# A change to a kernel

A Trainium2 kernel in Tile. Each change is traced through the code before it is run; then its result is given, and at the end why.

## The inputs

From the reference program:

~~~python
D_MODEL = 1024
BATCH = 1
SEQ = 1024
DEPTH = 1
HEAD_DIM = 64
SSM_WIDTH = 3 * D_MODEL // 8
FFT_WIDTH = D_MODEL // 4
ATT_WIDTH = D_MODEL - SSM_WIDTH - FFT_WIDTH
SSM_GROUP = 16
SSM_GROUPS = SSM_WIDTH // SSM_GROUP
SSM_STATE = 64
FFT_HEADS = FFT_WIDTH // HEAD_DIM
N_Q_HEADS = ATT_WIDTH // HEAD_DIM
N_KV_HEADS = 2
GQA_GROUP = N_Q_HEADS // N_KV_HEADS
KV_WIDTH = N_KV_HEADS * HEAD_DIM
IN_WIDTH = SSM_WIDTH + FFT_WIDTH + ATT_WIDTH + 2 * KV_WIDTH
WINDOW = 128
BLOCK = 128
KV_SPAN = 3 * BLOCK
D_FF = ((8 * D_MODEL // 3 + 255) // 256) * 256
DT_MIN = 1e-3
DT_MAX = 1e-1
RMS_EPS = 1e-6
NEG_INF = -1e30
PLE_DIM = 256
A_Q_HEADS = 8
A_KV_HEADS = 2
A_GROUP = A_Q_HEADS // A_KV_HEADS
A_WINDOW = 128
B_HEADS = 8
B_PATTERNS = ((128, 1), (512, 4), (2048, 16))
N_HEADS_TOTAL = A_Q_HEADS + B_HEADS
A_Q = A_Q_HEADS * HEAD_DIM
A_KV = A_KV_HEADS * HEAD_DIM
B_W = B_HEADS * HEAD_DIM
D_IN = A_Q + 2 * A_KV + 3 * B_W
D_MIX = A_Q + B_W
D_FF_2 = 2816
NUM_BUCKETS = 32
def setup_inputs(seed=0):
    out = dict(first_inputs(seed))
    for name, value in second_inputs(seed + 1).items():
        if name != "x":
            out[name + "_2"] = value
    return out
def setup_inputs(seed=0):
    import zlib
    import numpy as np
    out = dict(_drawn_inputs(seed))
    spreads = {}
    factors = {'b_ada': 2.981,
     'lam_re': 64.0,
     'log_dt': 24.352,
     'conv_b': 8.0,
     'ffn1_post_g_2': 3.534,
     'sinks_2': 8.0,
     'ffn2_pre_g_2': 3.091,
     'ffn2_post_g_2': 4.49,
     'ple_pre_g_2': 23.616,
     'lam_im': 8.0,
     'b_re': 8.0,
     'b_im': 8.0,
     'c_re': 8.0,
     'c_im': 8.0,
     'ple_post_g_2': 3.883}
    for name, (base, spread) in spreads.items():
        noise = np.random.default_rng([zlib.crc32(name.encode()), seed]).standard_normal(out[name].shape)
        drawn = base * np.exp(spread * noise) if base else spread * noise
        out[name] = __import__('jax').numpy.asarray(drawn.astype(out[name].dtype))
    for name, factor in factors.items():
        out[name] = (out[name] * factor).astype(out[name].dtype)
    return out
~~~

## The kernel

This version passes the check below. Parts that the changes do not touch are left out, as marked.

~~~python
import numpy as np
import concourse.bass as bass
import concourse.tile as tile
from concourse import mybir
F32 = mybir.dt.float32
F32R = mybir.dt.float32r
I32 = mybir.dt.int32
AF = mybir.ActivationFunctionType
OP = mybir.AluOpType
PSUM = bass.MemoryType.PSUM
DRAM = bass.MemoryType.DRAM
P = 128
D = 1024
NT = 8
# ... lines 15 to 18 left out
class Core:
    def __init__(self, tc, ctx, ident, wbufs=4):
# ... lines 21 to 23 left out
        self.ps = ctx.enter_context(tc.tile_pool(name="ps", bufs=1, space=PSUM))
        self.dr = ctx.enter_context(tc.tile_pool(name="dr", bufs=1, space=DRAM))
        for name, n, bufs in (("ss", 1, 4), ("rs_a", 1, 4), ("rs_i", 1, 4), ("rs_t", 1, 4), ("st0", 48, 2), ("st1", 48, 2)):
            self.g.tile([P, n], I32 if name == "rs_i" else F32, name=name, tag=name, bufs=bufs)
        self.A = [self.g.tile([P, 2, 24], F32, name=f"A{i}") for i in range(2)]
        self.taps = self.g.tile([P, 4, 44], F32, name="taps")
# ... lines 30 to 41 left out
    def raw(self, shape):
        t = self.g.tile([P, D], F32, name="raw", tag="raw", bufs=3)
        n = int(np.prod(shape[1:]))
        v = t[:, :n]
        if len(shape) == 3:
            v = v.rearrange("p (a b) -> p a b", a=shape[1])
        return v
    def split(self, hi, lo, src, eng=None):
        self.nc.scalar.activation(hi, src, AF.Copy)
        (eng or self.nc.vector).tensor_tensor(lo, src, f(hi), op=OP.subtract)
    def load_up(self, w, c0, eng=None):
        nc = self.nc
        r = self.raw([P, 8, P])
        nc.sync.dma_start(r, w[:, c0:c0 + P].rearrange("(k p) n -> p k n", p=P))
        hi = self.g.tile([P, 8, P], F32R, name="wh", tag="wh", bufs=self.wbufs)
        lo = self.g.tile([P, 8, P], F32R, name="wl", tag="wl", bufs=self.wbufs)
        self.split(hi, lo, r, eng)
        return hi, lo
    def wide(self, pool=None, n=0):
        if pool is None:
            return tuple(self.g.tile([P, D], F32R, name=t, tag=t, bufs=self.wbufs) for t in ("wh", "wl"))
        return tuple(pool.tile([P, D], F32R, name=f"{t}{n}") for t in ("wideh", "widel"))
    def load_row(self, pool, ap, mul=1.0):
        t = self.rows.pop(0) if self.rows else pool.tile([P, D], F32, name="row", tag="row", bufs=self.nrows)
        self.nc.sync.dma_start(t, ap.partition_broadcast(P))
        if mul is not None:
            self.nc.vector.tensor_scalar(t, t, mul * RS, None, op0=OP.mult)
        return t
    def hT_tiles(self):
        return [(self.g.tile([P, 8, 512], F32R, name="hh", tag="hh", bufs=2),
                 self.g.tile([P, 8, 512], F32R, name="hl", tag="hl", bufs=2)) for _ in range(2)]
    def mm(self):
        return self.ps.tile([P, 512], F32, name="mm", tag="mm", bufs=6)
    def mm3(self, out, a, b, start=True, stop=True):
        mm = self.nc.tensor.matmul
        mm(out, a[0], b[0], start=start, stop=False)
        mm(out, a[0], b[1], start=False, stop=False)
        mm(out, a[1], b[0], start=False, stop=stop)
    def up(self, out, w, hT, quarter=None):
        c = slice(0, 512) if quarter is None else slice(256 * (quarter % 2), 256 * (quarter % 2) + 256)
        for k in range(8):
            self.mm3(out[:, c], (w[0][:, k], w[1][:, k]), (hT[0][:, k, c], hT[1][:, k, c]), k == 0, k == 7)
    def quarters(self, ws, hT, h):
        ps = [self.mm() for _ in ws]
        for q in (2 * h, 2 * h + 1):
            while self.pend and self.pend[0][0] < 2 * q + 2:
                self.flush(0, 1)
            for p, w in zip(ps, ws):
# ... lines 90 to 92 left out
    def rstd(self, ss):
# ... lines 94 to 99 left out
        t = self.g.tile([P, 1], F32, name="rs_t", tag="rs_t", bufs=4)
        for c in (3.0, 12.0, 768.0):
            v.scalar_tensor_tensor(t, y, s, y, op0=OP.mult, op1=OP.mult)
            v.scalar_tensor_tensor(y, t, c, y, op0=OP.subtract, op1=OP.mult)
        return y
    def tmp(self, pool):
        return pool.tile([P, D], F32, name="tmp", tag=self.tmptag, bufs=self.tmps)
    def places(self, pool, tag, n):
        self.tmptag, self.tmps = tag, n
    def count(self):
        self.counted += 1
        return self.counted
    def meansq(self, x, junk):
        ss = self.g.tile([P, 1], F32, name="ss", tag="ss", bufs=4)
        self.nc.scalar.activation(junk, x, AF.Square, scale=1.0 / 32.0, accum_out=ss)
        return ss
    def scaled(self, y, row):
        ss = self.meansq(y, self.junk)
        self.nc.gpsimd.tensor_tensor(y, y, row, op=OP.mult)
        return self.rstd(ss)
    def norm(self, h, x, row, shift=None):
        ss = self.meansq(x, self.junk)
        if shift is None:
            self.nc.vector.scalar_tensor_tensor(h, x, self.rstd(ss), row, op0=OP.mult, op1=OP.mult)
        else:
            self.nc.gpsimd.tensor_tensor(h, x, row, op=OP.mult)
            self.nc.vector.scalar_tensor_tensor(h, h, self.rstd(ss), shift, op0=OP.mult, op1=OP.add)
    def close(self):
        if self.tail is not None:
            self.tail()
        self.tail = None
    def later(self, i, f):
        self.pend.append((i, f))
    def flush(self, keep=0, most=99):
        while len(self.pend) > keep and most > 0:
            self.pend.pop(0)[1]()
            most -= 1
    def transpose_in(self, h, hT, i):
        nc = self.nc
        hi, lo = hT[i // 4]
        c = slice((i % 4) * P, (i % 4) * P + P)
        for q in range(2):
            tp = self.ps.tile([P, 4, P], F32, name="tp", tag="tp", bufs=2)
            for k in range(4):
                nc.tensor.transpose(tp[:, k], h[:, (4 * q + k) * P:(4 * q + k + 1) * P], self.ident)
# ... lines 145 to 153 stand in the diff
            return fp.tile([P] + shape, dt, name="S", tag="S", bufs=3)
        sums = [big([2, 4, 512], F32R) for _ in range(3)]
        state = {}
        def conv_half(U, p, m, h, edge):
            c0 = h * 512
            w = [taps[:, a, m:m + 1] for a in range(4)]
            nc.scalar.activation(U[:, c0:c0 + 512], p, AF.Identity, bias=w[3], scale=w[1])
            v.scalar_tensor_tensor(U[:, c0 + 1:c0 + 512], p[:, :511], w[0], U[:, c0 + 1:c0 + 512], op0=OP.mult, op1=OP.add)
            v.scalar_tensor_tensor(U[:, c0:c0 + 511], p[:, 1:], w[2], U[:, c0:c0 + 511], op0=OP.mult, op1=OP.add)
            if h == 0:
                v.tensor_copy(edge, p[:, 511:512])
            else:
                v.scalar_tensor_tensor(U[:, 512:513], edge, w[0], U[:, 512:513], op0=OP.mult, op1=OP.add)
                v.scalar_tensor_tensor(U[:, 511:512], p[:, 0:1], w[2], U[:, 511:512], op0=OP.mult, op1=OP.add)
        def piece(j, part, h, p):
            st = state.setdefault(j, {"left": 4})
            st["left"] -= 1
            c = slice(h * 512, h * 512 + 512)
            if taps is not None:
                if part not in st:
                    st[part] = b4()
                    st[part, "e"] = fp.tile([P, 1], F32, name="edge", tag="edge", bufs=4)
                conv_half(st[part], p, j + part * nff, h, st[part, "e"])
                if not st["left"]:
                    s = st[0]
                    nc.scalar.activation(s, s, AF.Gelu_apprx_tanh)
                    v.tensor_tensor(s, s, st[1], op=OP.mult)
            else:
                if "s" not in st:
                    st["s"] = b4()
                s = st["s"]
                if part == 0:
                    nc.scalar.activation(s[:, c], p, AF.Silu)
                else:
                    v.tensor_tensor(s[:, c], s[:, c], p, op=OP.mult)
            if not st["left"]:
                nc.sync.dma_start(hidden[j], s)
        jobs = ((0, 0), (0, 1), (1, 0), (1, 1))
        ws = [k.load_up(w_gu, (j + part * nff) * P) for j, part in jobs]
        for h in range(2):
            for x, ps in zip(jobs, k.quarters(ws, hT, h)):
                piece(*x, h, ps)
        (h0, l0), (h1, l1) = hT
        up, dn = slice(0, 4), slice(4, 8)
        A11, A12, A22, S4 = (h0[:, up], l0[:, up]), (h0[:, dn], l0[:, dn]), (h1[:, dn], l1[:, dn]), (h1[:, up], l1[:, up])
        S1, S2, S3 = [(t[:, 0], t[:, 1]) for t in sums]
        for a in range(0, 4, 2):
            c = slice(a, a + 2)
            x21, x22, x11, x12 = xs = [b4().rearrange("p (a b) -> p a b", a=2) for _ in range(4)]
            for x, (hi, lo) in zip(xs, (S4, A22, A11, A12)):
                pool.tensor_tensor(x, f(hi[:, c]), f(lo[:, c]), op=OP.add)
            v.tensor_tensor(x22, x21, x22, op=OP.add)
            v.tensor_tensor(x21, x11, x21, op=OP.subtract)
            v.tensor_tensor(x11, x22, x11, op=OP.subtract)
            v.tensor_tensor(x12, x12, x11, op=OP.subtract)
            for x, (hi, lo) in ((x22, S1), (x11, S2), (x21, S3), (x12, S4)):
                k.split(hi[:, c], lo[:, c], x)
        def weights(j):
            rg, rv = k.raw([P, 8, P]), k.raw([P, 8, P])
            nc.sync.dma_start(rg, w_gu[:, j * P:j * P + P].rearrange("(k p) n -> p k n", p=P))
            nc.sync.dma_start(rv, w_gu[:, (j + nff) * P:(j + nff) * P + P].rearrange("(k p) n -> p k n", p=P))
            T = b4().rearrange("p (k n) -> p k n", k=8)
            pool.tensor_tensor(T[:, up], rv[:, up], rg[:, up], op=OP.subtract)
            W1 = [w.rearrange("p (k n) -> p k n", k=8) for w in k.wide()]
            k.split(*W1, rg)
            pool.tensor_tensor(T[:, dn], rv[:, dn], T[:, up], op=OP.subtract)
            pool.tensor_tensor(rv[:, up], rv[:, dn], rv[:, up], op=OP.subtract)
            W2 = [w.rearrange("p (k n) -> p k n", k=8) for w in k.wide()]
            k.split(*W2, T)
            W3 = [w.rearrange("p (k n) -> p k n", k=8) for w in k.wide()]
            k.split(*W3, rv)
            pool.tensor_tensor(T[:, up], rg[:, dn], T[:, dn], op=OP.subtract)
            t4 = b4(F32R).rearrange("p (a k n) -> p a k n", a=2, k=4)
            k.split(t4[:, 0], t4[:, 1], T[:, up])
            both = lambda W, c: (W[0][:, c], W[1][:, c])
            return dict(B11=both(W1, up), B21=both(W1, dn), T1=both(W2, up), T2=both(W2, dn), T3=both(W3, up),
                        B22=both(W3, dn), T4=(t4[:, 0], t4[:, 1]))
        def prod(ps, w, x, start):
            for a in range(4):
                for n, (y, z) in enumerate(((0, 0), (0, 1), (1, 0))):
                    nc.tensor.matmul(ps, w[y][:, a], x[z][:, a], start=start and a == 0 and n == 0, stop=a == 3 and n == 2,
                                     skip_group_check=True)
        lo, hi = slice(0, 512), slice(512, 1024)
        def finish_tile(j, A, w, s, V):
            prod(A, w["T4"], A22, False)
            if taps is None:
                nc.scalar.activation(s[:, hi], A, AF.Silu)
                v.tensor_tensor(s[:, hi], s[:, hi], V[:, hi], op=OP.mult)
            else:
                nc.scalar.activation(s[:, hi], A, AF.Copy)
                us = []
                for m, z in ((j, s), (j + nff, V)):
                    u = b4()
                    t = [taps[:, a, m:m + 1] for a in range(4)]
                    nc.scalar.activation(u, z, AF.Identity, bias=t[3], scale=t[1])
                    v.scalar_tensor_tensor(u[:, 1:], z[:, :D - 1], t[0], u[:, 1:], op0=OP.mult, op1=OP.add)
                    v.scalar_tensor_tensor(u[:, :D - 1], z[:, 1:], t[2], u[:, :D - 1], op0=OP.mult, op1=OP.add)
                    us.append(u)
                s = us[0]
# ... lines 253 to 258 stand in the diff
            A, B, C = k.mm(), None, None
            X = b4()
            prod(A, w["B11"], A11, True)
            nc.scalar.activation(X[:, lo], A, AF.Copy)
            if prev is not None:
                finish_tile(*prev)
            s, V = b4(), b4()
            B = k.mm()
            prod(B, w["B21"], A12, True)
            v.tensor_tensor(s[:, lo], B, X[:, lo], op=OP.add)
            if taps is None:
                nc.scalar.activation(s[:, lo], s[:, lo], AF.Silu)
            C = k.mm()
            prod(C, w["T1"], S1, True)
# ... lines 273 to 278 stand in the diff
                v.tensor_tensor(s[:, lo], s[:, lo], V[:, lo], op=OP.mult)
            prod(A, w["T3"], S3, False)
            v.tensor_tensor(V[:, hi], A, X[:, hi], op=OP.add)
            prev = (j, A, w, s, V)
        finish_tile(*prev)
        ys = [big([4, D], F32) for _ in range(2)]
        yacc = [ys[i // 4][:, i % 4] for i in range(NT)]
        def load(j):
            r = k.raw([P, D])
            nc.sync.dma_start(r, hidden[j])
            h = b4(F32R), b4(F32R)
            k.split(*h, r)
            r = k.raw([P, D])
            nc.sync.dma_start(r, w_down[j * P:(j + 1) * P, :])
            w = k.wide()
            k.split(*w, r)
            return h + w
        def down(ready, first, last):
            for i in range(NT):
                t = slice(i * P, i * P + P)
                for n in range(2):
                    c = slice(n * 512, n * 512 + 512)
                    po = k.mm()
                    for a, (hh, hl, wh, wl) in enumerate(ready):
                        k.mm3(po, (hh[:, t], hl[:, t]), (wh[:, c], wl[:, c]), a == 0, a == len(ready) - 1)
                    if first:
                        nc.scalar.activation(yacc[i][:, c], po, AF.Copy)
                    else:
                        v.tensor_tensor(yacc[i][:, c], yacc[i][:, c], po, op=OP.add)
                if last:
# ... lines 309 to 322 stand in the diff
        k.rows = []
def strip(k, pool, dram, width, n, bufs):
    t = pool.tile([P, n], F32, name=f"strip{n}", tag=f"strip{n}", bufs=bufs)
    k.nc.sync.dma_start(t, bass.AP(tensor=dram.tensor, offset=dram.offset + P - 1, ap=[[width - 1, P], [1, n]]))
    return t
class Filler:
    def __init__(self):
        self.jobs = []
        self.unit = -1
    def add(self, gen):
        self.jobs.append(gen)
        return gen
    def step(self):
        try:
            return next(self.jobs[0])
        except StopIteration:
            self.jobs.pop(0)
            return 0.0
    def fill(self, us, last):
        while us > 0 and last in self.jobs:
            us -= self.step()
    def finish(self, gen=None):
        while self.jobs and (gen is None or gen in self.jobs):
            self.step()
class Heads:
    def __init__(self, k, pool):
        self.k, self.pool, self.rest = k, pool, None
    def split_k(self, ps, h, KS, b=None):
        nc = self.k.nc
        c = slice(h * 512, h * 512 + 512)
        for s, a, o in ((0, slice(0, 64), slice(64, 128)), (1, slice(64, 128), slice(0, 64))):
            if b is None:
                nc.scalar.activation(KS[s][a, c], ps[a], AF.Copy)
                nc.vector.tensor_tensor(KS[s][o, c], ps[a], f(KS[s][a, c]), op=OP.subtract)
            else:
                nc.scalar.activation(KS[s][a, c], ps[a], AF.Identity, bias=b[a])
                nc.vector.scalar_tensor_tensor(KS[s][o, c], ps[a], b[a], f(KS[s][a, c]), op0=OP.add, op1=OP.subtract)
    def split_q(self, ps, b=None, copy=None):
        nc = self.k.nc
        H = self.pool.tile([P, 2, 512], F32R, name="qh", tag="qh", bufs=2)
        L = self.pool.tile([P, 2, 512], F32R, name="ql", tag="ql", bufs=2)
        for s, a, o in ((0, slice(0, 64), slice(64, 128)), (1, slice(64, 128), slice(0, 64))):
            for d in (a, o) if copy is None else (a,):
                if b is None:
                    nc.scalar.activation(H[d, s], ps[a], AF.Copy)
                else:
                    nc.scalar.activation(H[d, s], ps[a], AF.Identity, bias=b[a])
            for d in (a, o) if copy is None else (a,):
                if b is None:
                    nc.vector.tensor_tensor(L[d, s], ps[a], f(H[a, s]), op=OP.subtract)
                else:
                    nc.vector.scalar_tensor_tensor(L[d, s], ps[a], b[a], f(H[a, s]), op0=OP.add, op1=OP.subtract)
            if copy is not None:
                copy.tensor_copy(H[o, s], f(H[a, s]))
                copy.tensor_copy(L[o, s], f(L[a, s]))
        return H, L
    def k_tiles(self, tag, bufs):
        return [self.pool.tile([P, D], F32R, name=tag, tag=tag, bufs=bufs) for _ in range(2)]
    def v_half(self, ps, h, V, b=None):
        k, nc = self.k, self.k.nc
        t = self.pool.tile([P, 512], F32, name="vt", tag="vt", bufs=1)
        if b is None:
            nc.scalar.activation(t, ps, AF.Copy)
        else:
            nc.scalar.activation(t, ps, AF.Identity, bias=b)
        tp = k.ps.tile([P, 4, P], F32, name="tp", tag="tp", bufs=2)
        for a in range(4):
            nc.tensor.transpose(tp[:, a], t[:, a * P:(a + 1) * P], k.ident)
        nc.vector.tensor_copy(V[:, 4 * h:4 * h + 4], tp)
    def scores(self, i, Q, K, tiles, strips, off, eng, sink=None, width=1024):
# ... lines 393 to 395 left out
        q = slice((i % 4) * P, (i % 4) * P + P)
# ... lines 397 to 399 left out
        for s in range(2):
            St = pool.tile([P, width], F32, name="S", tag="S", bufs=6)
            S.append(St)
            init = 3.0e38 if sink is None else sink[:, s:s + 1]
            if sink is not None:
                eng[s].tensor_copy(St[:, n:n + 1], sink[:, s:s + 1])
            for c0 in range(0, n, 512):
# ... lines 407 to 410 left out
                p = k.mm()
# ... lines 412 to 416 left out
        ne = n + (sink is not None)
# ... lines 418 to 423 left out
    def output(self, i, S, V, vcol, tiles, done):
        k, nc, pool = self.k, self.k.nc, self.pool
        q = slice((i % 4) * P, (i % 4) * P + P)
        if i % 4 == 0:
            self.po = k.mm()
        po = self.po
        nt = len(tiles)
        def turn(b0):
            nb = min(2, nt - b0)
            tp = k.ps.tile([P, 4, P], F32, name="tp", tag="tp", bufs=2)
            for b in range(nb):
                for s in range(2):
                    nc.tensor.transpose(tp[:, 2 * b + s], S[s][:, (b0 + b) * P:(b0 + b + 1) * P], k.ident)
            PT = pool.tile([P, 4, P], F32, name="PT", tag="PT", bufs=3)
            if (b0 // 2) % 2 == 0:
                nc.scalar.activation(PT[:, :2 * nb], tp[:, :2 * nb], AF.Copy)
            else:
                nc.vector.tensor_copy(PT[:, :2 * nb], tp[:, :2 * nb])
            return b0, nb, PT
        def product(b0, nb, PT):
            for b in range(nb):
                j = b0 + b
                for s in range(2):
                    nc.tensor.matmul(po[s * 64:s * 64 + 64, q], V[:, tiles[j], vcol[s]:vcol[s] + 64], PT[:, 2 * b + s],
                                     start=j == 0, stop=j == nt - 1)
        prev = None
        for b0 in range(0, nt, 2):
            t = turn(b0)
            if prev is None:
# ... lines 453 to 456 left out
        def close():
            product(*prev)
            if i % 4 == 3:
                done(i // 4, po)
        self.rest = close
    def close(self):
        if self.rest is not None:
            self.rest()
        self.rest = None
class Mixture:
    def __init__(self, k, name):
        self.k = k
        self.d = [k.dr.tile([8, P, D], F32, name=f"{name}{a}") for a in range(2)]
    def put(self, pool, kt, h, src):
        c = slice(h * 512, h * 512 + 512)
        t = [pool.tile([P, 512], F32R, name=f"mix{a}", tag=f"mix{a}", bufs=2) for a in range(2)]
        self.k.split(t[0], t[1], src)
# ... lines 474 to 479 left out
WA, WB = 384, 1152
# ... lines 481 to 484 left out
def bias_tables(k, bp, tabs, rel_bias, onehot_a, mask_a, onehot_b, mask_b):
# ... lines 486 to 489 left out
    for a, (oh, mk) in enumerate(((onehot_a, mask_a), (onehot_b, mask_b))):
        tabs.append(k.dr.tile([8, P, (WA, WB)[a]], F32, name=f"tab{a}"))
        row = k.dr.tile([8, (WA, WB)[a]], F32, name=f"tabrow{a}")
        rows.append(row)
        for c0 in range(0, (WA, WB)[a], 384):
# ... lines 495 to 498 left out
            yield
            p = k.mm()
# ... lines 501 to 503 left out
            nc.sync.dma_start(row[:, c0:c0 + 384], m)
    yield
    for a in range(2):
        for h in range(8):
            nc.sync.dma_start(tabs[a][h], rows[a][h].partition_broadcast(P))
            yield
def attention2(k, hT, w_in, b_in, tabA, tabB, sinks, more):
    nc = k.nc
    with k.tc.tile_pool(name="att", bufs=1) as ap:
        H = Heads(k, ap)
# ... lines 514 to 521 left out
        first = {}
        def half(w, h, c0):
            if (c0, h) in first:
                p = first[c0, h]
            else:
                p = k.mm()
                for kk in range(8):
                    k.mm3(p, (w[0][:, kk], w[1][:, kk]), (hT[h][0][:, kk], hT[h][1][:, kk]), kk == 0, kk == 7)
                    yield 0.65, None
            yield 0.0, p
        def keys(name, c0):
            K = H.k_tiles("ks", 4)
            b = bc[:, c0 // P:c0 // P + 1]
            w = loaded.pop(c0, None) or k.load_up(w_in, c0)
            for h in range(2):
                for t, p in half(w, h, c0):
                    if p is not None:
                        H.split_k(p, h, K, b)
                    yield t
            res[name] = K
        def queries(p, h, c0):
            if not h:
                res["w", p] = loaded.pop(c0, None) or k.load_up(w_in, c0)
            for t, ps in half(res["w", p], h, c0):
                if ps is not None:
                    while F.unit < 8 * p - 5 + 4 * h:
                        yield GATE
                    res["q", p, h] = H.split_q(ps, bc[:, c0 // P:c0 // P + 1])
                yield t
        def values(name, c0):
            V = ap.tile([P, 8, P], F32, name="v", tag="v", bufs=2)
            b = bc[:, c0 // P:c0 // P + 1]
            w = loaded.pop(c0, None) or k.load_up(w_in, c0)
            for h in range(2):
                for t, p in half(w, h, c0):
                    if p is not None:
                        H.v_half(p, h, V, b)
                    yield t
            res[name] = V
        need, vals = [], []
        for p in range(4):
            F.add(keys(("k", p), 1280 + p * P))
            q0 = F.add(queries(p, 0, 768 + p * P))
            vals.append(F.add(values(("v", p), 1792 + p * P)))
            need.append((q0, F.add(queries(p, 1, 768 + p * P))))
        F.add(keys("ka", 512))
        vals += [F.add(values("va", 640))] * 4
        for p in range(4, 8):
            q0 = F.add(queries(p, 0, (p - 4) * P))
            need.append((q0, F.add(queries(p, 1, (p - 4) * P))))
# ... lines 572 to 577 left out
        def flush(n):
            while len(pend) > n:
                pend.pop(0)()
        cs = (1280, 768, 1792)
        loaded = {c: k.load_up(w_in, c) for c in cs}
        for h in range(2):
            for c, ps in zip(cs, k.quarters([loaded[c] for c in cs], hT, h)):
                first[c, h] = ps
        k.flush()
        mT = None
        for p in range(8):
# ... lines 589 to 596 left out
            if p == 7:
                F.finish()
                flush(0)
                H.close()
                mT = k.hT_tiles()
                mix.get(mT, slice(4, 8))
                mix.get(mT, slice(0, 3))
            def done(h, po, kt=kt, p=p):
                if p == 7:
                    k.split(mT[h][0][:, kt], mT[h][1][:, kt], po)
                else:
                    mix.put(ap, kt, h, po)
            for i in range(8):
# ... lines 610 to 612 left out
                if p < 4:
                    tiles, off, sink = list(range(i + 1)), 896 - i * P, None
                else:
                    tiles, off, sink = ([i - 1, i], 0, sk[:, 2 * p - 8:2 * p - 6]) if i else ([0], P, sk[:, 2 * p - 8:2 * p - 6])
                S = H.scores(i, Q, K, tiles, st, off, (nc.vector, nc.vector), sink)
# ... lines 618 to 623 left out
                def out(i=i, S=S, p=p, vc=vc, tiles=tiles, done=done):
                    F.finish(vals[p])
                    H.output(i, S, res["v", p] if p < 4 else res["va"], vc, tiles, done)
                pend.append(out)
        M.finish()
        flush(0)
        H.close()
    return mT
def project(k, mT, w, order, prep, finish, nrows):
# ... lines 633 to 635 left out
    with k.tc.tile_pool(name="proj", bufs=1) as pp:
# ... lines 637 to 639 left out
        for kt in order:
            r = k.raw([P, D])
# ... lines 642 to 644 left out
            k.split(wh, wl, r)
            ws[kt] = (wh, wl)
        for i in range(NT):
            t = slice((i % 4) * P, (i % 4) * P + P)
            hi, lo = mT[i // 4]
            y = k.tmp(pp)
            po = [k.mm(), k.mm()]
            for a, kt in enumerate(order):
                for n in range(2):
                    c = slice(n * 512, n * 512 + 512)
                    k.mm3(po[n], (hi[:, kt, t], lo[:, kt, t]), (ws[kt][0][:, c], ws[kt][1][:, c]),
                          a == 0, a == len(order) - 1)
            for n in range(2):
                c = slice(n * 512, n * 512 + 512)
                if bias is None:
                    nc.scalar.activation(y[:, c], po[n], AF.Copy)
                else:
                    nc.vector.tensor_tensor(y[:, c], po[n], bias[:, c], op=OP.add)
# ... lines 663 to 686 left out
def cmul(eng, out, a, b, t, neg_imag=False):
# ... lines 688 to 690 left out
    tt(out[0], t[0], t[1], op=OP.subtract)
    tt(t[0], a[0], b[1], op=OP.mult)
    tt(t[1], a[1], b[0], op=OP.mult)
    if neg_imag:
        eng.scalar_tensor_tensor(out[1], t[0], -1.0, t[1], op0=OP.mult, op1=OP.subtract)
# ... lines 696 to 702 left out
def exp_of(v, new, x):
    c, kf, r, p = new(), new(), new(), new()
    v.tensor_scalar(c, x, -87.0, 88.0, op0=OP.max, op1=OP.min)
    v.tensor_scalar(kf, c, 1.4426950408889634, MAGIC, op0=OP.mult, op1=OP.add)
    v.tensor_scalar(kf, kf, MAGIC, None, op0=OP.subtract)
# ... lines 708 to 710 left out
    i = new(I32)
# ... lines 712 to 715 left out
def sincos_of(v, new, z):
    kf, r, h2, s, c = new(), new(), new(), new(), new()
    v.tensor_scalar(kf, z, 0.15915494309189535, MAGIC, op0=OP.mult, op1=OP.add)
    v.tensor_scalar(kf, kf, MAGIC, None, op0=OP.subtract)
# ... lines 720 to 732 left out
class SSM:
    def __init__(self, k):
        self.k = k
        self.A = k.A
        self.uD = k.dr.tile([3 * P, 8, P], F32, name="uD")
        self.yD = k.dr.tile([3 * P, 8, P], F32, name="yD")
        self.LD = k.dr.tile([NG, 16, 15 * 16], F32, name="LD")
        self.XD = k.dr.tile([2, P, NG * P], F32, name="XD")
# ... lines 741 to 743 left out
    def params(self, SD, pool, lam_re, lam_im, log_dt, b_re, b_im, c_re, c_im, d_skip, diag16):
        k, nc, v = self.k, self.k.nc, self.k.nc.vector
        cnt = [0]
        def new(dt=F32):
            cnt[0] += 1
            return pool.tile([P, NG], dt, name=f"t{cnt[0]}")
        lr, li, ld = new(), new(), new()
        B = [pool.tile([P, NG, 16], F32, name=f"b{i}") for i in range(2)]
# ... lines 752 to 754 left out
        for d in range(2):
            o = slice(d * 64, d * 64 + 64)
# ... lines 757 to 759 left out
        yield
        dt = exp_of(v, new, ld)
        yield
        zr, zi = new(), new()
        v.tensor_tensor(zr, lr, dt, op=OP.mult)
        v.tensor_tensor(zi, li, dt, op=OP.mult)
        er = exp_of(v, new, zr)
        yield
        sn, cs = sincos_of(v, new, zi)
# ... lines 769 to 779 left out
        yield
# ... lines 781 to 785 left out
        nr, den, t = new(), new(), new()
# ... lines 787 to 791 left out
        fr, fi = new(), new()
# ... lines 793 to 798 left out
        v.tensor_tensor(fi, fi, t, op=OP.subtract)
        v.tensor_tensor(fi, fi, den, op=OP.mult)
        yield
        for d in range(2):
            o = slice(d * 64, d * 64 + 64)
            for i, b in enumerate((b_re, b_im)):
                nc.sync.dma_start(B[i][o], b[d].rearrange("g p c -> p g c"))
        for raw, c in zip(raws, (c_re, c_im)):
            for d in range(2):
                nc.sync.dma_start(raw[:, :, d], c.rearrange("(t g) c p -> (g c) t p", t=3))
        nc.sync.dma_start(dg, diag16)
        nc.sync.dma_start(ds, d_skip.rearrange("(g c) -> c g", g=NG))
        yield
# ... lines 812 to 814 left out
        up, dn = slice(0, 64), slice(64, 128)
        exs = []
        for n, (a, b) in enumerate((((7, -1), (0, 1)), ((1, 1), (8, -1)))):
            ex = [pool.tile([P, NG, 8], F32, name=f"ex{n}{i}") for i in range(2)]
            for e, src in zip(ex, (pr, pi)):
                for o, (s0, d) in ((up, a), (dn, b)):
                    sl = src[o, s0:s0 + 8] if d > 0 else src[o, s0 - 7:s0 + 1][:, ::-1]
                    v.tensor_copy(e[o].rearrange("q g s -> q s g"), sl)
            exs.append(ex)
        yield
        bd = [pool.tile([P, NG, 32], F32, name=f"bd{i}") for i in range(2)]
        C = []
        for i, raw in enumerate(raws):
            tp = k.ps.tile([P, 4, P], F32, name="tp", tag="tp", bufs=2)
            for t in range(3):
                nc.tensor.transpose(tp[:, t], raw[:, t].rearrange("r d p -> r (d p)"), k.ident)
            ct = pool.tile([P, NG, 16], F32, name=f"ct{i}")
            nc.vector.tensor_copy(ct.rearrange("q (t g) c -> q t (g c)", t=3), tp[:, :3])
            C.append(ct)
        Cn = pool.tile([P, NG, 16], F32, name="cn")
        v.tensor_scalar(Cn, C[1], -1.0, None, op0=OP.mult)
# ... lines 836 to 843 left out
        def turn(g0, W, XR):
            gs = slice(g0, g0 + 4)
            p = k.mm()
# ... lines 847 to 851 left out
            nc.scalar.activation(Lt, p[:32].rearrange("q (g c) -> q g c", g=4), AF.Copy)
# ... lines 853 to 855 left out
            for i in range(2):
                tp = k.ps.tile([P, 4, P], F32, name="tp", tag="tp", bufs=2)
                for g in range(4):
                    nc.tensor.transpose(tp[:, g], W[i][:, g].rearrange("q s c -> q (s c)"), k.ident)
                St = Sts[:, i]
                nc.scalar.activation(St, tp, AF.Copy)
# ... lines 862 to 864 left out
        def one(g0):
            gs = slice(g0, g0 + 4)
# ... lines 867 to 870 left out
            cmul(v, XR, ex[1], [x[:, gs, None].to_broadcast([P, 4, 8, 16]) for x in C], quad("xt", 1), neg_imag=True)
            Ws.append((g0, W, XR))
        p = k.mm()
        for g in range(NG):
            for i in range(2):
                nc.tensor.matmul(p[:16, g * 16:g * 16 + 16], bb[i][:, g], (C[0], Cn)[i][:, g], start=i == 0, stop=i == 1)
# ... lines 877 to 881 left out
        yield
        one(4)
        yield
        for g0 in range(0, NG, 4):
# ... lines 886 to 888 left out
            yield
# ... lines 890 to 894 left out
    def state_in(self, pool, SD):
        k, nc = self.k, self.k.nc
        Xv = self.X.rearrange("q j r g -> q r g j")
        def load(g0):
            S = pool.tile([P, 2, 4, P], F32, name="S", tag="S", bufs=3)
            for i in range(2):
                nc.gpsimd.dma_start(S[:, i].rearrange("q g c -> q (g c)"), SD[i, :, g0 * P:g0 * P + 512])
            return S
        Ss = [load(g0) for g0 in (0, 4, 8)]
        yield
        for g0 in range(0, NG, 4):
            if g0 >= 4 and g0 + 8 < NG:
                Ss.append(load(g0 + 8))
            S = Ss[g0 // 4]
            for i in range(2):
                p = k.mm()
# ... lines 911 to 913 left out
                nc.scalar.activation(Xv[:64, i, g0:g0 + 4], pv[:64], AF.Copy)
                nc.vector.tensor_copy(Xv[64:, i, g0:g0 + 4], pv[64:, :, ::-1])
                yield 4 * 0.22
# ... lines 917 to 924 left out
    def load_m(self, n):
        M = self.k.raw([P, 8, P])
# ... lines 927 to 930 left out
    def outputs(self, pool, M):
# ... lines 932 to 935 left out
        def load(g0):
            XR = pool.tile([P, 2, 4, P], F32, name="xr", tag="xr", bufs=3)
            for i in range(2):
                nc.sync.dma_start(XR[:, i].rearrange("q g c -> q (g c)"), self.XD[i, :, g0 * P:g0 * P + 512])
            return XR
        ld = [load(0), load(4), load(8)]
        yield
        for g0 in range(0, NG, 4):
            gs = slice(g0, g0 + 4)
            XR = ld[g0 // 4]
            H = pool.tile([P, 2, 4, P], F32, name="H", tag="H", bufs=2)
            nc.vector.memset(H[:64, :, :, 0:1], 0.0)
            nc.vector.memset(H[64:, :, :, e:P], 0.0)
            for i in range(2):
                nc.scalar.activation(H[:64, i, :, 1:], Xv[:64, i, gs, :e], AF.Copy)
                nc.vector.tensor_copy(H[64:, i, :, :e], Xv[64:, i, gs, :e][:, :, ::-1])
            p = k.mm()
            for g in range(4):
                o = p[:, g * P:(g + 1) * P]
                nc.tensor.matmul(o, XR[:, 0, g], H[:, 0, g], start=True, stop=False)
                nc.tensor.matmul(o, XR[:, 1, g], H[:, 1, g], start=False, stop=False)
# ... lines 957 to 959 left out
            nc.scalar.activation(Y[:, g0 % 8:g0 % 8 + 4], p.rearrange("q (g j) -> q g j", g=4), AF.Copy)
            if g0 + 12 < NG:
                ld.append(load(g0 + 12))
# ... lines 963 to 965 left out
    def load_y(self, m):
        y = self.k.raw([P, D])
        self.k.nc.sync.dma_start(y.rearrange("q (t c) -> q t c", t=8), self.yD[m * P:(m + 1) * P])
        return y
class Ada:
    def __init__(self, k, c, w_ada, b_ada):
# ... lines 972 to 976 left out
        self.rows = k.dr.tile([5, D], F32, name="modrows")
    def load(self, j, kt):
        r = self.k.raw([P, D])
        self.k.nc.sync.dma_start(r, self.w[kt * P:(kt + 1) * P, j * D:(j + 1) * D])
        return r
    def by_pe(self, j):
        k, nc = self.k, self.k.nc
        ps = [k.mm(), k.mm()]
        for kt in range(8):
            r = self.load(j, kt)
# ... lines 987 to 989 left out
            yield None
        yield ps
# ... lines 992 to 1000 left out
    def chunk(self, pool, j, gain, tag="acc", bufs=1):
# ... lines 1002 to 1005 left out
        for kt in range(8):
            r = self.load(j, kt)
            nc.vector.scalar_tensor_tensor(acc, r, self.c[:, kt:kt + 1], acc, op0=OP.mult, op1=OP.add)
            yield
        yield
        yield
        b = acc[0:1]
        ps = [k.mm(), k.mm()]
# ... lines 1014 to 1017 left out
        if gain is not None:
            g = k.raw([P, D])[0:1]
# ... lines 1020 to 1025 left out
def mixers1(k, x, ada, p, prep, finish):
# ... lines 1027 to 1030 left out
    SD = k.dr.tile([2, P, NG * P], F32, name="SD")
    ssm = SSM(k)
    def half(w, h):
        ps = k.mm()
        for kk in range(8):
            k.mm3(ps, (w[0][:, kk], w[1][:, kk]), (hT[h][0][:, kk], hT[h][1][:, kk]), kk == 0, kk == 7)
            yield 0.65, None, h
        yield 0.0, ps, h
    def ztile(c0):
        w = k.load_up(p["w_in"], c0)
        for h in range(2):
            yield from half(w, h)
    with tc.tile_pool(name="pre", bufs=1) as pre:
# ... lines 1044 to 1051 left out
        def stats(i):
# ... lines 1053 to 1055 left out
            nc.scalar.activation(t, t, AF.Copy, scale=r)
        def turn(i):
            for q in range(2):
                tp = k.ps.tile([P, 4, P], F32, name="tp", tag="tp", bufs=2)
                for a in range(4):
                    nc.tensor.transpose(tp[:, a], xs[i][:, (4 * q + a) * P:(4 * q + a + 1) * P], k.ident)
                for b in range(2):
                    nc.scalar.activation(xT[i // 4][2 * q + b][:, :, (i % 4) * P:(i % 4) * P + P], tp[:, 2 * b:2 * b + 2], AF.Copy)
# ... lines 1064 to 1066 left out
        for i in range(1, NT):
            next(pe[0])
            load_x(i)
            if i == PAR0:
                next(par)
        for i in range(AHEAD):
            stats(i)
        next(pe[0])
        for i in range(NT):
# ... lines 1076 to 1078 left out
            next(pe[1])
            if i < 6:
                next(par)
        cols = [column(p["g_pre_mix"], "gcol"), column(p["b_ada"][D:2 * D], "sccol"), column(p["b_ada"][:D], "shcol")]
        c = [ada.column(pre, next(g), name) for g, name in zip(pe, ("scale", "shift"))]
# ... lines 1084 to 1089 left out
        for h in range(2):
            hi, lo = hT[h]
            for a in range(8):
# ... lines 1093 to 1097 left out
                k.split(hi[:, a], lo[:, a], t)
            next(par)
# ... lines 1100 to 1102 left out
        for h in range(2):
            for m in range(3):
                for _, ps, _ in half(uw[m], h):
                    pass
                nc.scalar.activation(ut[m][:, :, h * 64:h * 64 + 64], ps.rearrange("q (k s) -> q s k", s=8), AF.Copy)
                if h:
                    ssm.put_u(m, ut[m])
                next(par)
                for _ in range(GN[3 * h + m]):
                    next(gate)
        fw.append(k.load_up(p["w_in"], 384 + P))
        for _, ps0, _ in half(fw[0], 0):
            pass
        for _ in par:
            pass
        for _ in gate:
# ... lines 1119 to 1123 left out
    with tc.tile_pool(name="za", bufs=1) as za:
# ... lines 1125 to 1138 left out
        next(st)
        for m in range(2):
            fh, fl = F[m]
            for h in range(2):
                ps = ps0
                if m or h:
                    for _, ps, _ in half(fw[m], h):
                        pass
                c = slice(h * 512, h * 512 + 512)
                k.split(fh[:, c], fl[:, c], ps)
        for i in range(2):
            pw = k.mm()
            for a in range(2):
                nc.tensor.matmul(pw[:, a * P:a * P + P], cb[:, a], wf[i], start=True, stop=True)
            k.split(wcs[i][0], wcs[i][1], pw[:, :256])
        for _ in st:
# ... lines 1155 to 1157 left out
        for par in range(2):
            acc = [k.mm(), k.mm()]
            for b in range(4):
                px = k.mm()
# ... lines 1162 to 1166 left out
                k.split(xh, xl, px)
                r = k.raw([P, D])
# ... lines 1169 to 1171 left out
                k.split(ch, cl, r)
                for i in range(2):
                    for a in range(2):
                        c = slice(i * 256 + a * P, i * 256 + a * P + P)
                        e = slice(a * 512, a * 512 + 512)
                        k.mm3(acc[i], (xh[:, c], xl[:, c]), (ch[:, e], cl[:, e]), b == 0 and a == 0, b == 3 and a == 1)
                next(tables, None)
                for _ in range(2):
                    next(scale, None)
            for i in range(2):
                if par == 0:
                    nc.scalar.activation(E[i], acc[i], AF.Copy)
                else:
                    y = za.tile([P, 512], F32, name="ff", tag="ff", bufs=1)
                    v.tensor_tensor(y, E[i], acc[i], op=OP.subtract)
# ... lines 1187 to 1189 left out
        for _ in scale:
            pass
    ws, M = {}, []
    def weights(kt):
        r = k.raw([P, D])
        nc.sync.dma_start(r, p["w_out"][kt * P:(kt + 1) * P, :])
        if kt not in ws:
            ws[kt] = k.wide()
        k.split(*ws[kt], r)
    with tc.tile_pool(name="zb", bufs=1) as zb:
        H = Heads(k, zb)
# ... lines 1201 to 1205 left out
        def keys():
            K = H.k_tiles("ks", 2)
            for t, ps, h in ztile(1024):
                if ps is not None:
                    H.split_k(ps, h, K)
                yield t
            res["k"] = K
        def values():
            V = zb.tile([P, 8, P], F32, name="v")
            for t, ps, h in ztile(1152):
                if ps is not None:
# ... lines 1217 to 1274 left out
    def product(i, kts):
        t = slice((i % 4) * P, (i % 4) * P + P)
        hi, lo = mT[i // 4]
        po = [k.mm(), k.mm()]
# ... lines 1279 to 1284 left out
        for n, po in enumerate(product(i, (3, 4, 5, 6))):
# ... lines 1286 to 1289 left out
    with tc.tile_pool(name="zy", bufs=1) as zy:
# ... lines 1291 to 1294 left out
        for _ in ys:
# ... lines 1296 to 1302 left out
    with tc.tile_pool(name="zc", bufs=1) as zc:
        wg = [zc.tile([P, 3, 384], F32R, name=f"wg{i}") for i in range(2)]
        yh = []
        def glu_input(m):
            y = ssm.load_y(m)
            nc.scalar.activation(y, y, AF.Gelu_apprx_tanh)
            yh.append([zc.tile([P, D], F32R, name=f"yh{m}{a}") for a in range(2)])
# ... lines 1310 to 1323 left out
        for m in range(3):
# ... lines 1325 to 1335 left out
            for h in range(2):
                src = y.rearrange("q (t c) -> q c t", t=8)[:, h * 64:h * 64 + 64]
                hi = mT[h][0][:, m].rearrange("q (c t) -> q c t", t=8)
                lo = mT[h][1][:, m].rearrange("q (c t) -> q c t", t=8)
# ... lines 1340 to 1343 left out
    with tc.tile_pool(name="zo", bufs=1) as zo:
# ... lines 1345 to 1389 left out
def embed(k, p_in, w_proj, tile, dest):
# ... lines 1391 to 1398 left out
    for i in range(NT):
# ... lines 1400 to 1402 left out
        tp = k.ps.tile([P, 4, P], F32, name="tp", tag="tp", bufs=2)
# ... lines 1404 to 1409 left out
        for n in range(2):
            c = slice(n * 512, n * 512 + 512)
            po = k.mm()
# ... lines 1413 to 1418 left out
def ple(k, pp, hT, e, w_gate, prep, finish):
# ... lines 1420 to 1432 left out
            w = tuple(pp.tile([P, D], F32R, name=f"wg{kt}", tag="b4", bufs=12) for _ in range(2))
# ... lines 1434 to 1439 left out
    def product(po, i, kts):
        t = slice((i % 4) * P, (i % 4) * P + P)
        hi, lo = hT[i // 4]
# ... lines 1443 to 1446 left out
    def load(i):
        t = pp.tile([P, D], F32, name="e", tag="b4", bufs=12)
        nc.sync.dma_start(t, e[i])
        return t
    es = [load(0), load(1)]
    first = [[k.mm(), k.mm()] for _ in range(3)]
# ... lines 1453 to 1455 left out
    for i in range(NT):
        if i < 3:
            po = first[i]
            product(po, i, range(4, 8))
        else:
            po = [k.mm(), k.mm()]
# ... lines 1462 to 1478 left out
def body(tc, ctx, p, out):
# ... lines 1480 to 1483 left out
    def step(n, rows, last=False, out=None, defer=True):
        new = [k.dr.tile([P, D], F32, name=f"x{n}_{i}") for i in range(NT)]
# ... lines 1486 to 1534 left out
    taps = k.taps
    for a in range(2):
        r = k.raw([P, P])
        nc.vector.memset(r, 0.0)
        for b in range(2):
            src = p["conv_w"][2 * a + b] if 2 * a + b < 3 else p["conv_b"]
            nc.sync.dma_start(r[b * 64:b * 64 + 44], src.rearrange("(m p) -> m p", p=P))
        tp = k.ps.tile([P, 4, P], F32, name="tp", tag="tp", bufs=2)
# ... lines 1543 to 1565 left out
    fin6, _ = step(6, rows6, last=True, out=out)
# ... lines 1567 to 1600 left out
~~~

## The check

Each version is built for the chip and then run in the instruction-level simulator with its race detector on. The run must end, and the outputs must be finite and agree with the reference within bounds. A version can fail by a data race, a semaphore race, a deadlock, NaN or inf, wrong values, a read of memory that it has not written, or a refusal by the build. The simulator fills memory that was never written with NaN and refuses most reads of bytes that still belong to an earlier tile. Tile gives a tile its slot at its first write; tiles of one tag take their slots in the order in which the code first writes them, while other ready work may be reordered; a deadlock over slots is found when the kernel is built.

## Change 1, to the kernel above

~~~diff
--- before.py
+++ after.py
@@ -145,9 +145,13 @@
             self.split(hi[:, 4 * q:4 * q + 4, c], lo[:, 4 * q:4 * q + 4, c], tp)
 def ffn(k, hT, w_gu, w_down, nff, prep, finish, taps=None, then=None):
     nc, v, pool = k.nc, k.nc.vector, k.nc.gpsimd
+    pairs = list(range(2, nff - 2, 2)) if taps is None else []
     with k.tc.tile_pool(name="ffn", bufs=1) as fp:
         k.places(fp, "b4", 12)
         hidden = k.dr.tile([nff, P, D], F32, name=f"hidden{k.count()}")
+        if pairs:
+            hsum = k.dr.tile([2 * len(pairs), P, D], F32, name=f"hsum{k.count()}")
+            wsum = k.dr.tile([2 * len(pairs), P, D], F32, name=f"wsum{k.count()}")
         def b4(dt=F32):
             return fp.tile([P, D], dt, name="b4", tag="b4", bufs=12)
         def big(shape, dt):
@@ -253,6 +257,25 @@
                 nc.scalar.activation(s, s, AF.Gelu_apprx_tanh)
                 v.tensor_tensor(s, s, us[1], op=OP.mult)
             nc.sync.dma_start(hidden[j], s)
+            if pairs:
+                made[j] = s
+        made = {}
+        def hidden_sums(j):
+            a, b = made.pop(j), made.pop(j + 1)
+            for o, x, y, op in ((b[:, hi], a[:, hi], b[:, hi], OP.add), (a[:, hi], a[:, lo], a[:, hi], OP.subtract),
+                                (a[:, lo], b[:, hi], a[:, lo], OP.subtract), (b[:, lo], b[:, lo], a[:, lo], OP.subtract)):
+                v.tensor_tensor(o, x, y, op=op)
+            nc.sync.dma_start(hsum[j - 2], a)
+            nc.sync.dma_start(hsum[j - 1], b)
+        def weight_sums(j):
+            a, b = b4(), b4()
+            nc.sync.dma_start(a, w_down[j * P:(j + 1) * P, :])
+            nc.sync.dma_start(b, w_down[(j + 1) * P:(j + 2) * P, :])
+            for o, x, y in ((a[:, lo], a[:, hi], a[:, lo]), (a[:, hi], b[:, hi], a[:, hi]),
+                            (b[:, hi], b[:, hi], a[:, lo]), (b[:, lo], b[:, lo], b[:, hi])):
+                v.tensor_tensor(o, x, y, op=OP.subtract)
+            nc.sync.dma_start(wsum[j - 2], a)
+            nc.sync.dma_start(wsum[j - 1], b)
         prev = None
         for j in range(2, nff):
             w = weights(j)
@@ -273,6 +296,10 @@
             nc.scalar.activation(X[:, hi], C, AF.Copy)
             prod(A, w["T2"], S2, False)
             nc.scalar.activation(X[:, lo], A, AF.Copy)
+            if j - 2 in pairs:
+                weight_sums(j - 2)
+            if j - 3 in pairs:
+                hidden_sums(j - 3)
             prod(C, w["B22"], S4, False)
             v.tensor_tensor(V[:, lo], C, X[:, lo], op=OP.add)
             if taps is None:
@@ -309,14 +336,73 @@
                     finish(fp, i, yacc[i])
                     if i >= 4:
                         k.flush(2, 1)
-        n = nff - 4
+        def sources(name, j):
+            row = lambda x: w_down[x * P:(x + 1) * P]
+            p = j - 2
+            return {1: (hidden[j][:, lo], row(j)[:, lo]), 2: (hidden[j + 1][:, lo], row(j + 1)[:, lo]),
+                    3: (hsum[p + 1][:, lo], row(j + 1)[:, hi]), 4: (hidden[j + 1][:, hi], wsum[p + 1][:, lo]),
+                    5: (hsum[p + 1][:, hi], wsum[p][:, lo]), 6: (hsum[p][:, lo], wsum[p + 1][:, hi]),
+                    7: (hsum[p][:, hi], wsum[p][:, hi])}[name]
+        def blocks():
+            for js in groups:
+                for name in (1, 2, 5, 3, 6, 7, 4):
+                    H = k.g.tile([P, 4, D], F32R, name="hh", tag="hh", bufs=2)
+                    L = k.g.tile([P, 4, D], F32R, name="hl", tag="hl", bufs=2)
+                    r = []
+                    for m, j in enumerate(js):
+                        x = k.raw([P, D]) if m == 0 else b4()
+                        for c, src in zip((lo, hi), sources(name, j)):
+                            nc.sync.dma_start(x[:, c], src)
+                        h, l = (H[:, m], L[:, m]) if m < 4 else k.wide()
+                        k.split(h, l, x)
+                        r.append(((h[:, lo], l[:, lo]), (h[:, hi], l[:, hi])))
+                    yield r
+        def group(first):
+            def chain(banks, h, c, start, new):
+                ops = next(ahead)
+                for i, po in enumerate(banks):
+                    t = slice(i * P, i * P + P)
+                    for m, (x, y) in enumerate(ops):
+                        for z, (a, b) in enumerate(((0, 0), (0, 1), (1, 0))):
+                            nc.tensor.matmul(po, x[a][:, t], y[b], start=start and m == 0 and z == 0,
+                                             stop=m == len(ops) - 1 and z == 2, skip_group_check=True)
+                    y = yacc[i + 4 * h][:, c]
+                    if first and new:
+                        nc.scalar.activation(y, po, AF.Copy)
+                    else:
+                        v.tensor_tensor(y, y, po, op=OP.add)
+            def others():
+                return [k.mm() for _ in range(2)] + [
+                    k.ps.tile([P, 4, P], F32, name="tp", tag="tp", bufs=2).rearrange("p a b -> p (a b)") for _ in range(2)]
+            U = [k.mm() for _ in range(4)]
+            chain(U, 0, lo, True, True)
+            chain(others(), 0, lo, True, False)
+            C = others()
+            chain(C, 1, hi, True, True)
+            chain(C, 0, hi, False, True)
+            chain(U, 0, hi, False, False)
+            chain(U, 1, hi, False, False)
+            chain(U, 1, lo, False, True)
+        groups = [pairs[:len(pairs) // 2], pairs[len(pairs) // 2:]] if pairs else []
+        if pairs:
+            def one_ahead(g):
+                was = next(g)
+                for x in g:
+                    yield was
+                    was = x
+                yield was
+            ahead = one_ahead(blocks())
+            for a in range(2):
+                group(a == 0)
+        plain = [j for j in range(nff) if j - j % 2 not in pairs]
+        n = len(plain) - 4
         for j in range(0, n, 2):
-            down([load(j), load(j + 1)], j == 0, False)
+            down([load(j) for j in plain[j:j + 2]], j == 0, False)
         rows = big([4, D], F32)
         k.rows = [rows[:, a] for a in range(3)]
         k.junk = rows[:, 3]
         prep(fp)
-        down([load(j) for j in range(n, nff)], False, True)
+        down([load(j) for j in plain[n:]], False, True)
         k.close()
         if then is not None:
             then(fp)
~~~

### Trace

**Step 1. The hunks.**
- Head: `pairs`, and DRAM tiles `hsum` and `wsum` of `[2*len(pairs), P, D]`.
- `finish_tile`: records `made[j] = s`. `hidden_sums` writes two finished b4 tiles in place. `weight_sums` takes two b4 tiles.
- Loop over j: calls both helpers between `prod(A, w["T2"]...)` and `prod(C, w["B22"]...)`.
- Down phase: `sources`, `blocks` (tags hh, hl, raw, b4, wh, wl), `group` (PSUM tags mm and tp), `one_ahead`, and `plain` replacing the old index range.

**Step 2. Index ranges.** D_FF is 2816, so nff = 22. Without taps `pairs` = 2, 4, ..., 18, nine entries. `hsum` has 18 rows; `hsum[j - 2]` and `hsum[j - 1]` run from 0 and 1 up to 16 and 17, in bounds. `plain` is 0, 1, 20, 21, so n = 0 and the middle `down` loop never runs. With taps `pairs` is empty, `plain` is all 22 and n = 18, as before.

**Step 3. Does `made` hold both tiles when popped?** `finish_tile(*prev)` in trip j completes j-1. `hidden_sums(2)` runs at j = 5, when made holds 2, 3, 4. The last one, 18, runs at j = 21, with 18, 19, 20 made. `made = {}` precedes the first call. Both halves of `s` are final by then: the hi half is multiplied in `finish_tile`, the lo half by `v.tensor_tensor(s[:, lo], s[:, lo], V[:, lo], op=OP.mult)` in its own trip. `nc.sync.dma_start(hidden[j], s)` reads the tile before the in-place write, a write-after-read dependency that Tile tracks on the tile.

**Step 4. Hidden algebra.** Let a be (A11 | A21) and b be (A12 | A22).
- b.hi = A21+A22 = S1.
- a.hi = A11-A21 = S3.
- a.lo = S1-A11 = S2.
- b.lo = A12-S2 = S4.

Each reads only what is still needed in its old or new form. Where an output equals an input it is the same range element for element, and VectorE's two-source op has no two-port mode, so the halves-split hazard that the Trainium skill (VectorE perf modes) describes does not arise.

**Step 5. Weight algebra.** With a = (B11 | B12) and b = (B21 | B22): a.lo = B12-B11 = T1; a.hi = B22-B12 = T3; b.hi = B22-T1 = T2; b.lo = B21-T2, which is minus T4. `sources` gives 5: S1·T1, 6: S2·T2, 7: S3·T3, 3: S4·B22, 4: A22·(-T4), 1: A11·B11, 2: A12·B21. All match the stored halves.

**Step 6. Do the chains add up?** `blocks` order is 1, 2, 5, 3, 6, 7, 4; the seven chains consume it thus:
- U = P1, into quadrant (0, lo), new.
- others = P2, added to (0, lo): C11.
- C = P5, into (1, hi), new.
- C = P5+P3, into (0, hi), new.
- U = P1+P6, added to (0, hi): P1+P6+P5+P3 = C12.
- U = P1+P6+P7, added to (1, hi): C22.
- U minus P4, into (1, lo), new: C21.

The signs are right. Each quadrant of `yacc` is copied once in the first group before any add, so the final `down(..., False, True)` reads written data. Group two only adds.

**Step 7. PSUM bits.** Can `start=False` at chains 4 to 7 meet a clear bit? U's four tiles get `start=True` at chain 1's first matmul over all 512 columns and 128 partitions, C's at chain 3. The PSUM page says the bits stay set until another first matmul in that bank, and each bank is held by one live tile. Mid-group reads by ScalarE and VectorE change no bits. The reads conflict with later matmuls in the same tile, which Tile serializes.

**Step 8. PSUM slots.** U takes 4 mm; `others()` takes 2 mm and 2 tp: eight banks. C needs those four back; their last readers are chain 2's adds, already traced. C is last read at chain 4. Group two's U takes the four released by chain 7 or C's two. No tile waits for a user that lies behind its own successor. `tp` holds 4·128 fp32, one bank, and flattens to 512 columns.

**Step 9. b4 slots, 12.** At j = 4 when `weight_sums` writes: s2, s3, t4, X, s4, a, b, so 7, or 8 with V4, which is first written after it. At j = 5 before `finish_tile`: s2, s3, s4, V4, t4 of 4, T, t4 of 5, X5, again 8. With V5: s2, s3, s4, t4, X, s5, V5. The limit is not reached. In `blocks` the b4 tiles are only staging, four at most per block, released by the split.

**Step 10. hh and hl, two slots.** H is `[P, 4, D]` F32R, 16 KiB per partition, the same as `[P, 8, 512]`, so the tag does not grow. The first H needs the old hT slot. hT's last printed reader here is `prod(A, w["T4"], A22, False)` in the last `finish_tile`, traced before `blocks` starts. One-ahead: the first `next(ahead)` writes blocks 1 and 2; the second writes block 3, waiting for chain 1's matmuls, which exist already. After the 14th block `one_ahead` yields `was` once more, so 14 calls get 14 items. Whether the omitted caller reads hT after `ffn` is not visible. New hT tiles written by `finish` come after every H in the code.

**Step 11. Group sizes and wide.** The groups are 4 and 5 pairs. For m = 4, `k.wide()` gives one wh/wl pair per block, with two blocks ahead at most, within a default of 4. `h[:, lo]` works on `[P, D]` and on `H[:, m]`. The stationary slice is `x[a][:, t]`, `[128, 128]`; moving is `[128, 512]`; output is `[128, 512]`. Shapes agree, and the token blocks i + 4h map to `yacc`.

**Step 12. DRAM order and names.** `hidden`, `hsum` and `wsum` are Tile DRAM tiles, so each read waits on its write. `groups` and `ahead` are bound before generators or `group` use them. The `S` tag keeps three sums, then two ys and rows, unchanged. The new vector ops in `hidden_sums` and `weight_sums` are F32 in SBUF; DMAs do not cast.

**Step 13. Precision.** The differences are made in fp32 and split into hi and lo as before; growth is a small factor, and the up projection already uses this scheme. The bound itself is unseen.

**Step 14. Weighing.** No fault was found. The riskiest new access is the reuse of hh slots for H while hT may still be read; the last `finish_tile`, ahead of `blocks()`, closes it in the printed code. The remaining doubt is rounding, and readers of hT in omitted lines. The forecast is a pass.

Verdict before the run: it passes the check (chance of passing: 85 in 100).

### Result

The version passed the check. It also gave the right result on a Trainium2 chip.

## Why change 1 passed

A near version produced NaN or inf:

~~~text
NonfiniteError: wsum4_10369 has 65536 nan elements, 100%
~~~

From that version to this one:

~~~diff
--- before.py
+++ after.py
@@ -297,7 +297,7 @@
             prod(A, w["T2"], S2, False)
             nc.scalar.activation(X[:, lo], A, AF.Copy)
-            if j % 2 == 0 and j - 4 in pairs:
-                weight_sums(j - 4)
-            if j % 2 == 1 and j - 3 in pairs:
+            if j - 2 in pairs:
+                weight_sums(j - 2)
+            if j - 3 in pairs:
                 hidden_sums(j - 3)
             prod(C, w["B22"], S4, False)
~~~

The easiest place to break is the pairing of trip number with pair in the j loop. `for j in range(2, nff)` ends at j = 21, since nff = 22, while `pairs` ends at 18. This version writes the weight sums under `if j - 2 in pairs`, which fires at j = 4, 6, ..., 20, so `weight_sums(18)` runs at j = 20. `hidden_sums` fires at j = 5, 7, ..., 21, so `hidden_sums(18)` runs in the last trip. All 18 rows of `wsum` and of `hsum` are written before `sources` reads them.

The near version called `weight_sums(j - 4)` on even j only. Its last call, at j = 20, served pair 16. Pair 18 would have needed j = 22, which the loop never reaches, so `wsum[16]` and `wsum[17]` stayed unwritten while `sources` still read them. The message fits: 65536 elements are 128 x 512, one half of a row tile, 100% NaN. The row is not named; likely it is `wsum[p][:, lo]` with p = 16, the first such read in the block order.

The deciding rule, that never-written memory holds NaN, comes from the check's description. That each row needs a writer follows from the code. The products then combine correctly: seven chains fill the four quadrants, and every quadrant is copied before it is added to.

The trace in hindsight. Steps 4 to 6 (the algebra and the chain order) and step 3 carry the forecast. Step 3 runs `hidden_sums` to its last trip, pair 18 at j = 21, but no step does the same for `weight_sums`. Step 9 meets it only at j = 4, and step 12's "each read waits on its write" assumes that the write exists. That uncounted last trip is exactly where the near version failed. Step 14 instead ranked the hh slot reuse as riskiest. Step 10 left readers of hT in omitted lines open, and step 13 left the error bound open; the pass settles both for the simulator, and the separate chip result covers the output there.

To carry over. When a loop gains helper calls guarded by an offset trip number, list the first and last index that each helper serves, and compare them with every row that is read later.
